# Finer loading of the late modulation rows, with the row-mean matmul and the row blocks of the attention phase rescheduled

A Trainium2 kernel in raw Bass, reviewed for correctness before it was run.

## The reference

~~~python
import jax, jax.numpy as jnp
from jax import lax
import numpy as np
D_MODEL = 2048
BATCH = 1
SEQ = 512
DEPTH = 1
GRID_W = 64
CTX_LEN = 256
EPS = 1e-6
N_MOD = 6
M_HEADS = 4
M_HEAD_DIM = 256
M_WIDTH = M_HEADS * M_HEAD_DIM
M_CHUNK = 64
M_GATES = 4 * M_HEADS
M_COLS = 4 * M_WIDTH + M_GATES
CV_WIDTH = D_MODEL - M_WIDTH
CV_KSIZE = 31
CV_COLS = 2 * CV_WIDTH
D_MIX = M_WIDTH + CV_WIDTH
N_COLS = M_COLS + CV_COLS
PEER_HEADS = 8
PEER_NKEYS = 128
PEER_EXPERTS = PEER_NKEYS * PEER_NKEYS
PEER_QDIM = 256
PEER_HALF = PEER_QDIM // 2
PEER_TOPK = 16
PEER_BLOCK = 128
kernel_name = 'hybrid_mlstm_conformer_peer_dit'
def rmsnorm(x, g):
    xf = x.astype(jnp.float32)
    y = xf * lax.rsqrt(jnp.mean(xf * xf, -1, keepdims=True) + EPS)
    return (y * g.astype(jnp.float32)).astype(x.dtype)
def layernorm(x, g, b):
    xf = x.astype(jnp.float32)
    mu = jnp.mean(xf, -1, keepdims=True)
    d = xf - mu
    y = d * lax.rsqrt(jnp.mean(d * d, -1, keepdims=True) + EPS)
    return (y * g.astype(jnp.float32) + b.astype(jnp.float32)).astype(x.dtype)
def modulate(h, shift, scale):
    return h * (1 + scale) + shift
def mlstm_scan(q, k, v, i_pre, f_pre):
    B, H, L, d = q.shape
    nc = L // M_CHUNK
    log_f = jax.nn.log_sigmoid(f_pre)
    def chunks(t):
        t = t.reshape(B, H, nc, M_CHUNK, *t.shape[3:])
        return jnp.moveaxis(t, 2, 0)
    xs = tuple(chunks(t) for t in (q, k, v, i_pre, log_f))
    causal = jnp.tril(jnp.ones((M_CHUNK, M_CHUNK), dtype=bool))
    def step(carry, inp):
        C, n, m = carry
        qb, kb, vb, ib, fb = inp
        b = jnp.cumsum(fb, -1)
        log_d = jnp.where(causal, b[..., :, None] - b[..., None, :] + ib[..., None, :], -jnp.inf)
        inter = b + m[..., None]
        m_row = jnp.maximum(inter, jnp.max(log_d, -1))
        w = jnp.exp(log_d - m_row[..., None])
        s_inter = jnp.exp(inter - m_row)
        qk = jnp.einsum('bhtd,bhsd->bhts', qb, kb) * w
        num = jnp.einsum('bhts,bhse->bhte', qk, vb) + s_inter[..., None] * jnp.einsum('bhtd,bhde->bhte', qb, C)
        den = jnp.sum(qk, -1) + s_inter * jnp.einsum('bhtd,bhd->bht', qb, n)
        h = num / jnp.maximum(jnp.abs(den), jnp.exp(-m_row))[..., None]
        b_last = b[..., -1]
        log_u = b_last[..., None] - b + ib
        m_new = jnp.maximum(b_last + m, jnp.max(log_u, -1))
        a = jnp.exp(b_last + m - m_new)
        u = jnp.exp(log_u - m_new[..., None])
        C_new = a[..., None, None] * C + jnp.einsum('bhs,bhsd,bhse->bhde', u, kb, vb)
        n_new = a[..., None] * n + jnp.einsum('bhs,bhsd->bhd', u, kb)
        return (C_new, n_new, m_new), h
    init = (jnp.zeros((B, H, d, d), jnp.float32), jnp.zeros((B, H, d), jnp.float32), jnp.zeros((B, H), jnp.float32))
    _, h = lax.scan(step, init, xs)
    return jnp.moveaxis(h, 0, 2).reshape(B, H, L, d)
def mlstm_bidir(pc, px, gate_bias, norm_w):
    p = jnp.concatenate([pc, px], 1).astype(jnp.float32)
    B, L, _ = p.shape
    q, k, v, o = [p[..., j * M_WIDTH:(j + 1) * M_WIDTH] for j in range(4)]
    gates = p[..., 4 * M_WIDTH:] + gate_bias.astype(jnp.float32)
    def heads(t):
        return t.reshape(B, L, M_HEADS, M_HEAD_DIM).transpose(0, 2, 1, 3)
    q = heads(q) * (M_HEAD_DIM ** -0.5)
    k = heads(k)
    v = heads(v)
    g = gates.reshape(B, L, 4, M_HEADS).transpose(2, 0, 3, 1)
    def rev(t):
        return jnp.concatenate([jnp.flip(t[:, :, :CTX_LEN], 2), jnp.flip(t[:, :, CTX_LEN:], 2)], 2)
    h_fwd = mlstm_scan(q, k, v, g[0], g[1])
    h_bwd = rev(mlstm_scan(rev(q), rev(k), rev(v), rev(g[2]), rev(g[3])))
    h = h_fwd + h_bwd
    h = h * lax.rsqrt(jnp.mean(h * h, -1, keepdims=True) + EPS)
    h = h.transpose(0, 2, 1, 3).reshape(B, L, M_WIDTH) * norm_w.astype(jnp.float32) * jax.nn.sigmoid(o)
    h = h.astype(pc.dtype)
    return h[:, :CTX_LEN], h[:, CTX_LEN:]
def conformer_conv(p, n_seq, seq_len, conv_w, conv_b, ln_g, ln_b):
    B, N, _ = p.shape
    u = p[..., :CV_WIDTH] * jax.nn.sigmoid(p[..., CV_WIDTH:])
    u = u.reshape(n_seq, seq_len, CV_WIDTH)
    y = lax.conv_general_dilated(u, conv_w[:, None, :], window_strides=(1,),
                                 padding=[(CV_KSIZE // 2, CV_KSIZE // 2)],
                                 dimension_numbers=('NWC', 'WIO', 'NWC'),
                                 feature_group_count=CV_WIDTH) + conv_b
    y = jax.nn.silu(layernorm(y, ln_g, ln_b))
    return y.reshape(B, N, CV_WIDTH)
def peer(h, w_query, sub_keys, u_emb, v_emb):
    B, N, D = h.shape
    t = h.reshape(B * N, D)
    T = t.shape[0]
    q = (t @ w_query).reshape(T, PEER_HEADS, 2, PEER_HALF)
    s = jnp.einsum('thpk,pnk->thpn', q, sub_keys).astype(jnp.float32)
    s_val, s_idx = lax.top_k(s, PEER_TOPK)
    cand = s_val[..., 0, :, None] + s_val[..., 1, None, :]
    cand_idx = s_idx[..., 0, :, None] * PEER_NKEYS + s_idx[..., 1, None, :]
    best, pos = lax.top_k(cand.reshape(T, PEER_HEADS, PEER_TOPK * PEER_TOPK), PEER_TOPK)
    expert = jnp.take_along_axis(cand_idx.reshape(T, PEER_HEADS, PEER_TOPK * PEER_TOPK), pos, -1)
    gate = jax.nn.softmax(best, -1).astype(t.dtype)
    nb = T // PEER_BLOCK
    def block(args):
        tb, eb, gb = args
        ub = jnp.take(u_emb, eb, axis=0)
        vb = jnp.take(v_emb, eb, axis=0)
        act = jax.nn.gelu(jnp.einsum('td,ted->te', tb, ub), approximate=False) * gb
        return jnp.einsum('te,ted->td', act, vb)
    out = lax.map(block, (t.reshape(nb, PEER_BLOCK, D),
                          expert.reshape(nb, PEER_BLOCK, PEER_HEADS * PEER_TOPK),
                          gate.reshape(nb, PEER_BLOCK, PEER_HEADS * PEER_TOPK)))
    return out.reshape(B, N, D)
def setup_inputs(seed: int = 0) -> dict:
    key = jax.random.key(seed)
    ks = jax.random.split(key, 24)
    D = D_MODEL
    def nrm(k, shape, s):
        return jax.random.normal(k, shape, jnp.float32) * s
    gate_base = jnp.concatenate([jnp.zeros((M_HEADS,), jnp.float32), jnp.linspace(3.0, 6.0, M_HEADS, dtype=jnp.float32),
                                 jnp.zeros((M_HEADS,), jnp.float32), jnp.linspace(3.0, 6.0, M_HEADS, dtype=jnp.float32)])
    return {
        'x': nrm(ks[0], (BATCH, SEQ, D), 1.0),
        'c': nrm(ks[1], (BATCH, D), 1.0),
        'ctx': nrm(ks[2], (BATCH, CTX_LEN, D), 1.0),
        'c_ctx': nrm(ks[3], (D,), 1.0),
        'w_mod': nrm(ks[4], (DEPTH, D, N_MOD * D), 0.5 * D ** -0.5),
        'b_mod': nrm(ks[5], (DEPTH, N_MOD * D), 0.02),
        'g_mix': 1.0 + nrm(ks[6], (DEPTH, D), 0.02),
        'g_ffn': 1.0 + nrm(ks[7], (DEPTH, D), 0.02),
        'w_in': nrm(ks[8], (DEPTH, D, N_COLS), D ** -0.5),
        'b_gate': gate_base + nrm(ks[9], (DEPTH, M_GATES), 0.1),
        'g_mhn': 1.0 + nrm(ks[10], (DEPTH, M_WIDTH), 0.02),
        'conv_w': nrm(ks[11], (DEPTH, CV_KSIZE, CV_WIDTH), CV_KSIZE ** -0.5),
        'conv_b': nrm(ks[12], (DEPTH, CV_WIDTH), 0.02),
        'cn_g': 1.0 + nrm(ks[13], (DEPTH, CV_WIDTH), 0.02),
        'cn_b': nrm(ks[14], (DEPTH, CV_WIDTH), 0.02),
        'w_out': nrm(ks[15], (DEPTH, D_MIX, D), D_MIX ** -0.5),
        'w_query': nrm(ks[16], (DEPTH, D, PEER_HEADS * PEER_QDIM), D ** -0.5),
        'sub_keys': nrm(ks[17], (DEPTH, 2, PEER_NKEYS, PEER_HALF), PEER_HALF ** -0.5),
        'u_emb': nrm(ks[18], (DEPTH, PEER_EXPERTS, D), D ** -0.5),
        'v_emb': nrm(ks[19], (DEPTH, PEER_EXPERTS, D), 1.0),
        'g_final': 1.0 + nrm(ks[20], (D,), 0.02),
    }
def reference(x, c, ctx, c_ctx, w_mod, b_mod, g_mix, g_ffn, w_in, b_gate, g_mhn, conv_w, conv_b,
              cn_g, cn_b, w_out, w_query, sub_keys, u_emb, v_emb, g_final):
    B, N, D = x.shape
    rows = N // GRID_W
    for l in range(DEPTH):
        need_ctx = l < DEPTH - 1
        mod_x = (jax.nn.silu(c) @ w_mod[l] + b_mod[l]).reshape(B, N_MOD, 1, D)
        mod_c = (jax.nn.silu(c_ctx)[None] @ w_mod[l] + b_mod[l]).reshape(1, N_MOD, 1, D)
        sh1, sc1, ga1, sh2, sc2, ga2 = [mod_x[:, j] for j in range(N_MOD)]
        csh1, csc1, cga1, csh2, csc2, cga2 = [mod_c[:, j] for j in range(N_MOD)]
        hx = modulate(rmsnorm(x, g_mix[l]), sh1, sc1)
        hc = modulate(rmsnorm(ctx, g_mix[l]), csh1, csc1)
        px = hx @ w_in[l]
        pc_m = hc @ w_in[l, :, :M_COLS]
        m_ctx, m_lat = mlstm_bidir(pc_m, px[..., :M_COLS], b_gate[l], g_mhn[l])
        cv_lat = conformer_conv(px[..., M_COLS:], B * rows, GRID_W, conv_w[l], conv_b[l], cn_g[l], cn_b[l])
        x = x + ga1 * (jnp.concatenate([m_lat, cv_lat], -1) @ w_out[l])
        x = x + ga2 * peer(modulate(rmsnorm(x, g_ffn[l]), sh2, sc2), w_query[l], sub_keys[l], u_emb[l], v_emb[l])
        if need_ctx:
            cv_ctx = conformer_conv(hc @ w_in[l, :, M_COLS:], B, CTX_LEN, conv_w[l], conv_b[l], cn_g[l], cn_b[l])
            ctx = ctx + cga1 * (jnp.concatenate([m_ctx, cv_ctx], -1) @ w_out[l])
            ctx = ctx + cga2 * peer(modulate(rmsnorm(ctx, g_ffn[l]), csh2, csc2), w_query[l], sub_keys[l], u_emb[l], v_emb[l])
    return rmsnorm(x, g_final)
_drawn_inputs = setup_inputs
def setup_inputs(seed=0):
    import zlib
    import numpy as np
    out = dict(_drawn_inputs(seed))
    spreads = {}
    factors = {'g_mix': 3.34,
     'g_mhn': 67.899,
     'conv_b': 4.159,
     'cn_g': 56.284,
     'cn_b': 60.404,
     'g_final': 23.435,
     'g_ffn': 11.752}
    for name, (base, spread) in spreads.items():
        noise = np.random.default_rng([zlib.crc32(name.encode()), seed]).standard_normal(out[name].shape)
        drawn = base * np.exp(spread * noise) if base else spread * noise
        out[name] = __import__('jax').numpy.asarray(drawn.astype(out[name].dtype))
    for name, factor in factors.items():
        out[name] = (out[name] * factor).astype(out[name].dtype)
    return out
~~~

## The kernel before

This version passed the check below.

Parts that the change does not touch are left out, as marked.

~~~python
import concourse.bass as bass
from concourse import mybir
from contextlib import ExitStack
F32 = mybir.dt.float32
F32R = mybir.dt.float32r
BF16 = mybir.dt.bfloat16
U32 = mybir.dt.uint32
ALU = mybir.AluOpType
ACT = mybir.ActivationFunctionType
AX = mybir.AxisListType
P = 128
D = 2048
KT = D // P
T = 512
C = 256
L = T + C
LT, CT = T // P, C // P
NB = 512
QT = KT // 4
GRID_W, ROWS = 64, T // 64
EPS = 1e-6
HEADS, HD = 4, 256
MW = HEADS * HD
GATES = 4 * HEADS
GATE0 = 4 * MW
CONV0 = GATE0 + GATES
CW = D - MW
CTILES = CW // P
TAPS = 31
PADW = GRID_W + TAPS - 1
PH, NK, TOPK = 8, 128, 16
SLOTS = PH * TOPK
BIG = 1e30
NEG = -3.0e38
U0 = 16
V0 = U0 + NK
CHUNK = 64
JD = LT - 1
TD = JD * P
CHUNKS = TD // CHUNK
GROUP = 4
GROUPS = NK // GROUP
PRE = 44
CHUNK_UNITS = 12
GROUPS_AT = (0, 0, 2, 1, 2, 1, 2, 2, 1, 2, 1, 2)
PAIRED, KV_R, WO_R = 8, 32, 48
SUMMED = 12
FIRST = 4
MOD1 = 8
MOD2 = (22, 23, 23, 8)
WO = tuple(n + 16 - SUMMED for n in MOD2)
WQ = tuple(n + 4 for n in WO)
# ... lines 53 to 64 left out
ROW_ORDER = (0, 1, 3, 2)
def rows_used_up(b, q):
    return 32 + WO_R + 4 * (b - SUMMED) + ROW_ORDER.index(q) + 1
BANK_ORDER = (0, 4, 1, 2, 5, 3)
CONV_TURN = 10
CONV_LAST = 40
def hybrid_layer(nc, x, c, ctx_in, c_ctx, w_mod, b_mod, g_mix, g_ffn, w_in, w_gate, b_gate, g_mhn, conv_w, conv_b,
                 cn_g, cn_b, w_out, w_query, keys_t, u_t, u_rows, v_t, v_rows, g_final, out):
    mod_dram = nc.dram_tensor("mod_rows", [4 * D], F32)
    part_dram = nc.dram_tensor("mod_row_parts", [4, 4 * D], F32)
    q_dram = nc.dram_tensor("q", [P, 8, T], F32)
    o_dram = nc.dram_tensor("sigmoid_o", [P, 8, T], F32)
    k_dram = nc.dram_tensor("k", [P, 8, L], F32)
    v_dram = nc.dram_tensor("v", [P, 6, HEADS, HD], F32)
    gate_dram = nc.dram_tensor("gate_table", [CHUNKS, NK, NK, CHUNK], F32)
    neuron_dram = nc.dram_tensor("neurons", [NK, NK, TD], F32)
    x2_dram = nc.dram_tensor("x_after_mixer", [T, D], F32)
    with ExitStack() as ctx:
        def sem(name):
            return ctx.enter_context(nc.semaphore(name))
        def region(name, words, stack=ctx):
            return stack.enter_context(nc.sbuf_tensor(name, [P, words], F32))
# ... lines 87 to 96 left out
        with ExitStack() as parts:
            ring_lo = region("ring_lo", 8192, parts)[:, :].rearrange("p (q w) -> p q w", q=4)
        R0 = region("ring", 8192)[:, :]
        with ExitStack() as mixer:
            low = region("low", 28696, mixer)
# ... lines 102 to 154 left out
        with ExitStack() as sweep:
# ... lines 156 to 163 left out
            ga2_last = region("ga2_last", NB, sweep)[:, :]
        ring = R0.rearrange("p (q k n) -> p q k n", q=4, n=NB)
        x_slot = [top[:, i * D:(i + 1) * D] for i in (0, 1, 2, 3, 2, 3)]
        first_w = top[:, 8192:12288].rearrange("p (s w) -> p s w", s=2)
# ... lines 168 to 179 left out
        UPW = ROWS * PADW
# ... lines 181 to 196 left out
        qT = low[:, 4096:8192].rearrange("p (f t) -> p f t", t=T)
        v_aug = low[:, 8192:14360].rearrange("p (s h e) -> p s h e", s=6, h=HEADS)
        probT = low[:, 14360:20504].rearrange("p (d s t) -> p d s t", d=2, t=T)
        row_buf_c = low[:, 21528:22552].rearrange("p (b n) -> p b n", b=2)
        kT = low[:, 22552:28696].rearrange("p (f t) -> p f t", t=L)
        oT = top[:, 0:4096].rearrange("p (f t) -> p f t", t=T)
        h_sum = top[:, 8216:12312].rearrange("p (j h e) -> p j h e", j=LT, h=HEADS)
        m_rows = row_place[0:64, :]
        g_col = col_place[:, 0:384].rearrange("p (s r) -> p s r", r=64)
# ... lines 206 to 242 left out
        bank = ctx.enter_context(nc.psum_tensor("bank", [P, 8, 512], F32))
# ... lines 244 to 255 left out
        csig_made = sem("csig_made")
        dve_a = sem("dve_a")
        crep_made = sem("crep_made")
        x_squared = sem("x_squared")
        modulated1 = sem("modulated1")
        h_hi = sem("h_hi")
        h_split = sem("h_split")
        whi_made = sem("whi_made")
        first_full = [sem(f"first_full{s}") for s in range(2)]
        wsplit_made = sem("wsplit_made")
        gate_split_made = sem("gate_split_made")
        kv_free = sem("kv_free")
        spill_stored = sem("spill_stored")
        ln_squared = sem("ln_squared")
        ln_std_made = sem("ln_std_made")
        gate_nat = sem("gate_nat")
        gate_clear = sem("gate_clear")
        gate_spread = sem("gate_spread")
        gate_turned = sem("gate_turned")
        qk_loaded = [sem(f"qk_loaded{h}") for h in range(HEADS)]
        row_full = [sem(f"row_full{h}") for h in range(2)]
        row_added = sem("row_added")
        row_taken = sem("row_taken")
        row_meaned = sem("row_meaned")
        v_loaded = [sem(f"v_loaded{h}") for h in range(HEADS)]
        o_loaded = sem("o_loaded")
        conv_hi = sem("conv_hi")
        conv_lo = sem("conv_lo")
        ht_hi = sem("ht_hi")
        ht_lo = sem("ht_lo")
        parts_loaded = sem("parts_loaded")
        rows_summed = sem("rows_summed")
        rows_stored = sem("rows_stored")
        x_rms = sem("x_rms")
        mod_bank_free = sem("mod_bank_free")
        h_made = sem("h_made")
        tr_full = sem("tr_full")
        tr_free = sem("tr_free")
        set_free = sem("set_free")
        glu_done = sem("glu_done")
        glu_used = sem("glu_used")
        conv_step = sem("conv_step")
        pass_full = sem("pass_full")
# ... lines 299 to 385 left out
        def weight_words(r):
            return first_w[:, r % 2, :] if r < FIRST else ring[:, ring_place(r)[0], :, :].rearrange("p k n -> p (k n)")
        def weight_rest(r):
            return first_lo[:, r % 2, :] if r < FIRST else ring_lo[:, ring_place(r)[0], :]
        def split_hi(act, r):
            if r < FIRST:
                act.wait_ge(first_full[r % 2], 16 * (r // 2 + 1))
            else:
                at, loads = ring_place(r)
# ... lines 395 to 404 left out
        def _(sp):
            def part(w, b, q):
                return w[b, q, :, :].rearrange("p (k n) -> p k n", n=NB)
            def load(at, src):
                sp.dma_start(ring[:, at, :, :], src).then_inc(quarter_full[at], 16)
            def weight_load(r, src):
                if r < FIRST + 3:
                    sp.wait_ge(quarter_used, row_used(28 + r % 3))
                elif r < WO_R:
# ... lines 414 to 422 left out
            def first_load(r):
                if r >= 2:
                    sp.wait_ge(quarter_used, weights_used(r - 2))
                sp.dma_start(first_w[:, r % 2, :], w_in[0, r, :, :]).then_inc(first_full[r % 2], 16)
            for i in range(8):
                for q in range(4):
                    if i:
                        sp.wait_ge(quarter_used, row_used(4 * i + q - 4))
                    load(q, part(w_mod, mod_block(i), q))
                if i == 0:
                    for t in range(LT):
# ... lines 434 to 436 left out
            def in_load(r):
                weight_load(r, part(w_in, r // 4, r % 4))
            def row_halves(r):
                b, q = r // 4, r % 4
                for h in range(2):
                    if r == 0:
                        sp.wait_ge(quarter_used, row_used(31))
                    else:
                        sp.wait_ge(row_added, 4 * (r - 1) + 2 * (h + 1))
                    sp.dma_start(ring[:, 3, 2 * h:2 * h + 2, :],
                                 part(w_mod, 8 + b, q)[:, 2 * h:2 * h + 2, :])\
                      .then_inc(row_full[h], 16)
            in_load(4)
            for i in range(LT, LT + CT):
                sp.wait_ge(tr_full, 4 * LT)
                x_load(i)
            in_load(5)
            in_load(6)
            row_halves(0)
            for r in range(1, 4 * PAIRED):
                row_halves(r)
                in_load(r + 6)
            late, weight = 4 * PAIRED, 4 * PAIRED + 6
            for halves, weights in ((1, 4), (1, 1), (1, 2), (4, 1), (3, 1), (3, 1), (3, 0)):
                for _ in range(halves):
                    row_halves(late)
                    late += 1
                for _ in range(weights):
                    in_load(weight)
                    weight += 1
            def row_load(b, q):
                if b > SUMMED:
                    sp.wait_ge(quarter_used, rows_used_up(b - 1, q))
                elif q < 3:
                    sp.wait_ge(quarter_used, weights_used(WO_R - 3 + q))
                else:
                    sp.wait_ge(row_added, 16 * SUMMED)
                load(q, part(w_mod, 8 + b, q))
            for q in ROW_ORDER[0:3]:
                row_load(SUMMED, q)
            sp.wait_ge(quarter_used, weights_used(WO_R - 1))
            sp.wait_ge(spill_stored, 16 * 6)
            def qk_load(h):
                sp.dma_start(qT[:, 2 * h:2 * h + 2, :], q_dram[:, 2 * h:2 * h + 2, :]).then_inc(qk_loaded[h], 16)
                sp.dma_start(kT[:, 2 * h:2 * h + 2, :], k_dram[:, 2 * h:2 * h + 2, :]).then_inc(qk_loaded[h], 16)
            def v_load_head(h):
                sp.dma_start(v_aug[:, :, h, 0:HD], v_dram[:, :, h, :]).then_inc(v_loaded[h], 16)
            qk_load(0)
            row_load(12, ROW_ORDER[3])
            qk_load(1)
            for q in ROW_ORDER:
                row_load(13, q)
            sp.wait_ge(spill_stored, 16 * 8)
            v_load_head(0)
            qk_load(2)
            for q in ROW_ORDER:
                row_load(14, q)
            v_load_head(1)
            qk_load(3)
            v_load_head(2)
            v_load_head(3)
            for q in ROW_ORDER:
                row_load(15, q)
            sp.wait_ge(gate_dve, 9)
            sp.dma_start(oT, o_dram[:, :, :]).then_inc(o_loaded, 16)
            for b in range(4):
                for q in range(4):
                    weight_load(WO_R + 4 * b + q, part(w_out, b, (q + 2) % 4))
            for r in range(U0):
                b, q = r // 4, r % 4
                if b == 0:
                    sp.wait_ge(quarter_used, weights_used(WO_R + 12 + q))
                    load(q, part(w_query, 0, q))
                else:
                    sp.wait_ge(split_made, 2 * (r - 3))
                    sp.dma_start(ring[:, q, :, :], part(w_query, b, q)).then_inc(quarter_full[q], 16)
            with sp.Fori(0, NK // 4) as i:
                for q in range(4):
                    sp.wait_ge(split_made, i * 8 + 2 * (U0 + q - 3))
                    sp.dma_start(ring[:, q, :, :].rearrange("p k n -> p (k n)"),
                                 u_t[bass.ds(i * 4 + q, 1), :, :].rearrange("a p n -> p (a n)"))\
                      .then_inc(quarter_full[q], 16)
            def v_load(unit, group, q):
                sp.wait_ge(split_made, unit * 2 + 2 * (V0 - 3))
                sp.dma_start(ring[:, q, :, :].rearrange("p k n -> p (k n)"),
                             v_t[bass.ds(group, 1), q, :, :].rearrange("g p n -> p (g n)"))\
                  .then_inc(quarter_full[q], 16)
# ... lines 524 to 568 left out
        def _(pool):
# ... lines 570 to 587 left out
            for r in range(WO_R):
# ... lines 589 to 613 left out
                if r == 31:
# ... lines 615 to 621 left out
                    pool.sem_inc(glu_done, 1)
            for h in range(HEADS):
                pool.wait_ge(s_copied, 6 * (h + 1))
                for s in range(6):
# ... lines 626 to 641 left out
            pool.wait_ge(mrow_stored[1], 16 * 3)
            pool.wait_ge(m_full, 2 * HEADS)
            pool.dma_start(row_parts[0:32, 0, :], part_dram[0, 0:2 * D].rearrange("(r n) -> r n", n=P))\
                .then_inc(parts_loaded, 16)
# ... lines 646 to 661 left out
            def rest_half(r, h):
                at = slice(h * 1024, (h + 1) * 1024)
                pool.wait_ge(hi_made, 2 * r + h + 1)
                nc.gpsimd.tensor_tensor(split[:, r % 2, 1, at].bitcast(F32R),
                                        ring[:, r % 4, :, :].rearrange("p k n -> p (k n)")[:, at],
                                        split[:, r % 2, 0, at], op=ALU.subtract).then_inc(split_made, 1)
            rest_half(0, 0)
# ... lines 669 to 693 left out
        def _(act):
# ... lines 695 to 753 left out
            def take_rows(b):
                act.wait_ge(row_added, 16 * (b + 1))
                if b >= 4:
                    act.wait_ge(mrow_stored[0], 16)
# ... lines 758 to 764 left out
            def store_late():
# ... lines 766 to 768 left out
                act.wait_ge(mrow_made, 3)
                act.dma_start(part_dram[:, PAIRED * NB:SUMMED * NB].rearrange("j (b n) -> b j n", b=4),
                              late_out[0:P:32, :].unsqueeze(1).to_broadcast([4, 4, NB])).then_inc(mrow_stored[0], 16)
            def copy_row(b, n, buf):
                act.wait_ge(quarter_used, rows_used_up(b, ROW_ORDER[3]))
                if b >= 14:
                    act.wait_ge(mrow_stored[b % 2], (16 * 3, 16 * 2)[b % 2])
# ... lines 776 to 876 left out
            for n in range(4):
                for q in range(4):
# ... lines 879 to 884 left out
                    if n == 0 and q == 2:
                        take_rows(PAIRED - 1)
                    if n == 1 and q == 1:
                        store_rows(1)
# ... lines 889 to 907 left out
            nc.scalar.activation(e_col, bank[:, 7, 0:256].rearrange("p (s r) -> p s r", r=64), ACT.Copy)\
                .then_inc(set_free, 1)
            for h in range(HEADS):
                for s in range(6):
                    act.wait_ge(s_full, 6 * h + s + 1)
# ... lines 913 to 935 left out
            def hi_half(q, h):
                at = slice(h * 1024, (h + 1) * 1024)
                nc.scalar.activation(split[:, q % 2, 0, at].bitcast(F32R),
                                     ring[:, q, :, :].rearrange("p k n -> p (k n)")[:, at], ACT.Copy)\
                    .then_inc(hi_made, 1)
            act.wait_ge(conv_done, 8)
            for f in range(CTILES):
                nc.scalar.activation(mix_hi[:, 8 + f, :].bitcast(F32R), convT[:, f, :], ACT.Copy)\
                    .then_inc(conv_hi, 1)
            act.wait_ge(p_made, 6 * HEADS)
            act.wait_ge(p_back_made, 6 * HEADS)
            split_hi(act, WO_R)
            split_hi(act, WO_R + 1)
# ... lines 949 to 1129 left out
        def _(dve):
# ... lines 1131 to 1189 left out
                nc.vector.tensor_tensor(weight_rest(r).bitcast(F32R), weight_words(r), weight_slot(r), ALU.subtract)\
                    .then_inc(wsplit_made, 1)
            def sum_rows(r):
                b, q = r // 4, r % 4
                rows = bank[:, 3 + 4 * (b % 2), :]
                if q == 0:
                    dve.wait_ge(set_free, b + 3)
                for kk in range(QT):
                    if kk % 2 == 0:
                        dve.wait_ge(row_full[kk // 2], 16 * (r + 1))
                    factor = c_silu[:, q * QT + kk:q * QT + kk + 1]
                    if q == 0 and kk == 0:
                        nc.vector.tensor_scalar(rows, ring[:, 3, kk, :], factor, None, ALU.mult).then_inc(row_added, 1)
                        continue
                    dve.wait_ge(row_added, 4 * r + kk)
                    nc.vector.scalar_tensor_tensor(rows, ring[:, 3, kk, :], factor, rows, ALU.mult, ALU.add)\
                        .then_inc(row_added, 1)
            def sum_late(r):
                b, q = r // 4, r % 4
                acc = late_acc[b - PAIRED]
                for kk in range(QT):
                    if kk % 2 == 0:
                        dve.wait_ge(row_full[kk // 2], 16 * (r + 1))
                    factor = c_silu[:, q * QT + kk:q * QT + kk + 1]
                    if q == 0 and kk == 0:
                        nc.vector.tensor_scalar(acc, ring[:, 3, kk, :], factor, None, ALU.mult).then_inc(row_added, 1)
                        continue
                    dve.wait_ge(row_added, 4 * r + kk)
                    nc.vector.scalar_tensor_tensor(acc, ring[:, 3, kk, :], factor, acc, ALU.mult, ALU.add)\
                        .then_inc(row_added, 1)
            turn_at = {}
            n = 0
            for t in range(CONV_TURN, WO_R):
                turn_at[n] = t
                n += {20: 2, 31: 3}.get(t, 6 if t < 4 * PAIRED else 14)
            def conv_turn(n):
                t = turn_at.get(n)
                if t is None:
                    return
                split_lo(t)
                if t - 5 < 4 * PAIRED:
                    sum_rows(t - 5)
            for r in range(CONV_TURN - 5):
                sum_rows(r)
# ... lines 1234 to 1320 left out
            for r in range(8):
                col = 32 * (r // HEADS) + r % HEADS
                last = nc.vector.tensor_tensor(pick[:, r, :].bitcast(F32R), ident[:, col:col + 1].to_broadcast([P, P]),
                                               ident[:, 64 + col:65 + col].to_broadcast([P, P]), ALU.add)
# ... lines 1325 to 1342 left out
            def head_square(h, j):
# ... lines 1344 to 1347 left out
                nc.vector.tensor_tensor_reduce(out=gate_w, in0=hs, in1=hs, scale=1.0, scalar=0.0,
                                               op0=ALU.mult, op1=ALU.add,
                                               accum_out=hssq[:, 4 * j + h:4 * j + h + 1])\
                    .then_inc(h_summed, 1)
            dve.wait_ge(set_free, 2 + PAIRED + 2)
            diagonals(0)
            for s in range(4):
                product(0, s)
            for h in range(HEADS):
                product(h, 4)
                product(h, 5)
                for j in range(LT):
                    if h:
                        head_square(h - 1, j)
                if h + 1 < HEADS:
                    diagonals(h + 1)
                for d in range(2):
                    for j in range(LT):
# ... lines 1366 to 1385 left out
                        nc.vector.scalar_tensor_tensor(hs, nb[:, 0:HD], inverse, hs, ALU.mult, ALU.add)\
                            .then_inc(num_free, 1)
                        if h + 1 < HEADS:
                            product(h + 1, j)
                        else:
# ... lines 1391 to 1394 left out
            dve.wait_ge(num_step, steps)
            for h in range(HEADS):
                for j in range(LT):
                    hs = h_sum[:, j, h, :]
# ... lines 1399 to 1429 left out
            def add_out(b, j):
                part = x2[:, j, b * NB:(b + 1) * NB]
                nc.vector.tensor_tensor(part, part, bank[:, 4 * (b % 2) + j, :], ALU.add).then_inc(wo_step, 1)
            for b in range(3):
                dve.wait_ge(quarter_used, weights_used(WO_R + 4 * b + 3))
# ... lines 1435 to 1469 left out
            for k in range(KT):
                dve.wait_ge(tr2_hi, k + 1)
                part = bank[:, k % 4, :]
                nc.vector.tensor_scalar(part, part, h2_scale[:, k:k + 1], h2_shift[:, k:k + 1], ALU.mult, ALU.add)\
                    .then_inc(h2_step, 1)
                dve.wait_ge(h2_step, k + 1)
                nc.vector.tensor_tensor(h2_lo[:, k, :, :].bitcast(F32R), part.rearrange("p (j t) -> p j t", j=LT),
                                        h2_hi[:, k, :, :], ALU.subtract).then_inc(tr2_free, 1)
                if k == 4:
# ... lines 1479 to 1640 left out
            def flush(unit, j):
                src = full_bank(unit, j)
                part = acc[:, j, (unit % 4) * NB:(unit % 4 + 1) * NB]
                if unit < 4:
                    nc.vector.tensor_copy(part, src).then_inc(sum_free, 1)
                    return
                dve.wait_ge(sum_free, JD * (unit - 4) + j + 1)
                nc.vector.tensor_tensor(part, part, src, ALU.add).then_inc(sum_free, 1)
            def merge(unit, j):
                q = unit % 4
                o = JD * q + j
                part = acc[:, j, q * NB:(q + 1) * NB]
                flush(unit, j)
                dve.wait_ge(sum_free, JD * unit + j + 1)
                nc.vector.tensor_tensor(part, part, ga2_part[q], ALU.mult).then_inc(merge_step, 1)
                dve.wait_ge(merge_step, 2 * o + 1)
                nc.vector.tensor_tensor(part, part, x2_dense[:, j, q * NB:(q + 1) * NB], ALU.add)\
                    .then_inc(merge_step, 1)
            def finish(j):
# ... lines 1660 to 1733 left out
        def _(pe):
# ... lines 1735 to 1752 left out
            def row_quarter(n, at, q, final=3):
                for j in range(QT):
                    last = mm(bank[32 * j:32 * j + 32, n, :], c_rep[:, q * QT + j, :], ring[:, at, j, :],
                              start=q == 0, stop=q == final, tile_position=(0, 32 * j))
                last.then_inc(quarter_used, 1)
# ... lines 1758 to 1783 left out
            def first_piece(r, kk, tiles=range(4)):
                k = r * QT + kk
                pe.wait_ge(wsplit_made, r + 1)
                pe.wait_ge(h_split, k + 1)
                for m in tiles:
                    last = mm3(bank[:, m, :], weight_parts(r, kk, slice(m * P, (m + 1) * P)), h_parts(k, slice(0, T)),
                               k == 0, k == KT - 1)
                if kk == QT - 1 and 3 in tiles:
                    last.then_inc(quarter_used, 1)
            for n in range(32):
# ... lines 1794 to 1808 left out
            first_piece(2, 3)
            for kk in range(QT):
                first_piece(3, kk)
            pe.wait_ge(mod_bank_free, 2 + 8)
            def row_unit(b, q, n):
                pe.wait_ge(quarter_full[q], 16 * (MOD2[q] + b - SUMMED + 1))
                row_quarter(n, q, q, ROW_ORDER[3])
            def mean_rows(g):
                pe.wait_ge(row_taken, 4 * (g + 1))
# ... lines 1818 to 1820 left out
                last.then_inc(row_meaned, 1)
            def mean_late():
                pe.wait_ge(row_added, 16 * SUMMED)
                pe.wait_ge(gate_nat, 2)
                for b in range(4):
                    last = mm(bank[32 * b:32 * b + 32, 7, :], mean_w[:, 0:32], late_acc[b], start=True, stop=True,
                              tile_position=(0, 32 * b))
                last.then_inc(row_meaned, 1)
            for j in range(1, PAIRED):
                par = j % 2
                pe.wait_ge(set_free, j + 1)
                for q in range(4):
                    r = 4 * j + q
                    pe.wait_ge(wsplit_made, r + 1)
                    for kk in range(QT):
                        k = q * QT + kk
                        if r in (5, 6):
                            pe.wait_ge(set_free, 3)
# ... lines 1839 to 1843 left out
                                pe.wait_ge(mrow_made, 1)
                            if k == 0 and j > 1 and m == 3:
                                pe.wait_ge(row_taken, j - 1)
                            last = mm3(bank[:, 4 * par + m, :], weight_parts(r, kk, slice(m * P, (m + 1) * P)),
                                       h_parts(k, slice(0, T)), k == 0, k == KT - 1)
                    last.then_inc(quarter_used, 1)
                    if r == 20:
                        pe.wait_ge(set_free, j + 2)
                        mean_rows(0)
            def context_part(r, kk, m, first_use=None):
                k, b = (r % 4) * QT + kk, 4 + m // 2
                if first_use:
                    first_use(b)
                return mm3(bank[:, b, (m % 2) * C:(m % 2 + 1) * C], weight_parts(r, kk, slice(m * P, (m + 1) * P)),
                           h_parts(k, slice(T, L)), k == 0 and m % 2 == 0, k == KT - 1 and m % 2 == 1)
            def kv_block(n):
                for q in range(4):
                    r = KV_R + 4 * n + q
                    pe.wait_ge(wsplit_made, r + 1)
                    for kk in range(QT):
                        k = q * QT + kk
                        seen = []
                        def first_use(b):
                            if k or b in seen:
                                return
                            seen.append(b)
                            if n:
                                pe.wait_ge(kv_free, 6 * (n - 1) + BANK_ORDER.index(b) + 1)
                            elif b >= 4:
                                pe.wait_ge(set_free, 2 + PAIRED)
                            elif b == 3:
                                pe.wait_ge(row_taken, PAIRED - 1)
                        if n < 2:
                            for m in range(4):
                                first_use(m)
                                mm3(bank[:, m, :], weight_parts(r, kk, slice(m * P, (m + 1) * P)),
                                    h_parts(k, slice(0, T)), k == 0, k == KT - 1)
                                if r > KV_R:
                                    last = context_part(r, kk, m, first_use)
                        else:
                            for b in BANK_ORDER:
                                first_use(b)
                                last = mm3(bank[:, b, :], h_parts(k, slice(b * P, (b + 1) * P)),
                                           weight_parts(r, kk, slice(0, NB)), k == 0, k == KT - 1)
                    if r == KV_R:
                        pe.wait_ge(set_free, 2 + PAIRED)
                        for kk in range(QT):
                            for m in range(4):
                                last = context_part(r, kk, m)
                    last.then_inc(quarter_used, 1)
                    if r == KV_R + 14:
                        mean_late()
                    if r == KV_R + 4:
                        mean_rows(1)
                    if r == KV_R + 8:
                        pe.wait_ge(mrow_made, 2)
                        norm_pass(1, ln_tile_sum)
                    if r == KV_R + 10:
                        norm_pass(CTILES + 2, ln_square_sum)
            def norm_pass(count, tile_sum):
                pe.wait_ge(ln_step, count)
                mm(bank[:, 6, :], mean_w, tile_sum, start=True, stop=True).then_inc(pass_full, 1)
            pe.wait_ge(h_split, 2 * KT)
            kv_block(0)
            kv_block(1)
            kv_block(2)
            pe.wait_ge(gate_split_made, 2)
            pe.wait_ge(ln_std_made, 1)
            for k in range(KT):
                w = [gate_split[:, h, k * GATES:(k + 1) * GATES] for h in range(2)]
                mm3(bank[0:GATES, 6, :], w, h_parts(k, slice(0, T)), k == 0, k == KT - 1)
                last = mm3(bank[0:GATES, 7, 0:C], w, h_parts(k, slice(T, L)), k == 0, k == KT - 1)
            last.then_inc(pass_full, 1)
            kv_block(3)
            pe.wait_ge(gate_dve, 9)
            for s in range(6):
                at = C + s * P if s < LT else (s - LT) * P
                nc.tensor.transpose(bank[:, 6, 64 * s:64 * s + 64], g_nat[:, at:at + P], ident[0:64, 0:64])
            pe.wait_ge(mrow_made, 3)
            for s in range(LT):
                last = nc.tensor.transpose(bank[:, 7, 64 * s:64 * s + 64], e_nat[:, s * P:(s + 1) * P],
                                           ident[0:64, 0:64])
            last.then_inc(pass_full, 1)
            pe.wait_ge(kv_free, 18 + BANK_ORDER.index(4) + 1)
            def row_block(b, order=ROW_ORDER):
                if b >= 14:
                    pe.wait_ge(mrow_made, b - 10)
                for q in order:
                    row_unit(b, q, 6 + b % 2)
            def head_scores(h):
                for d in range(2):
                    if h:
                        pe.wait_ge(w_made, 12 * h)
                    mm(bank[:, 2 + d, :], pick[:, HEADS * d + h, :].bitcast(F32R), m_split.bitcast(F32R), start=True,
                       stop=True).then_inc(m_full, 1)
                pe.wait_ge(qk_loaded[h], 32)
                for s in range(6):
                    n = 6 * h + s
                    if n >= 2:
                        pe.wait_ge(s_copied, n - 1)
                    for k in range(2):
                        last = mm(bank[:, s % 2, :], kT[:, 2 * h + k, s * P:(s + 1) * P], qT[:, 2 * h + k, :],
                                  start=k == 0, stop=k == 1)
                    last.then_inc(s_full, 1)
            for q in ROW_ORDER[0:3]:
                row_unit(12, q, 4)
            pe.wait_ge(kv_free, 24)
            pe.wait_ge(pick_made, 2)
            head_scores(0)
            row_unit(12, ROW_ORDER[3], 4)
            pe.wait_ge(set_free, 2 + PAIRED + 2)
            row_block(13, ROW_ORDER[0:3])
            for h in range(HEADS):
                if h + 1 < HEADS:
                    head_scores(h + 1)
                if h == 0:
                    row_block(13, ROW_ORDER[3:])
                if h == 1:
                    row_block(14)
                pe.wait_ge(v_loaded[h], 16)
                if h == 0:
                    pe.wait_ge(mrow_made, 4)
                for d in range(2):
                    pe.wait_ge((p_made, p_back_made)[d], 6 * (h + 1))
                    for j in range(LT):
                        n = 8 * h + 4 * d + j
                        keys = [4, 5] + [s for s in range(LT) if (s <= j if d == 0 else s >= j)]
                        if n >= 2:
                            pe.wait_ge(num_free, n - 1)
                        for i, s in enumerate(keys):
                            last = mm(bank[:, 4 + n % 2, 0:HD + 1], probT[:, d, s, j * P:(j + 1) * P],
                                      v_aug[:, s, h, :], start=i == 0, stop=i == len(keys) - 1)
                        last.then_inc(num_full, 1)
                if h == 2:
                    row_block(15)
            def mix_unit(r):
                b, q = (r - WO_R) // 4, (r - WO_R) % 4
                pe.wait_ge(wsplit_made, r + 1)
                def product(kk, j):
                    k = (q + 2) % 4 * QT + kk
                    at = slice(j * P, (j + 1) * P)
                    return mm3(bank[:, 4 * (b % 2) + j, :], [mix_hi[:, k, at], mix_lo[:, k, at]],
                               weight_parts(r, kk, slice(0, NB)), q == 0 and kk == 0, q == 3 and kk == 3)
                if r == WO_R + 15:
                    for j in range(LT):
                        for kk in range(QT):
                            last = product(kk, j)
                        last.then_inc(tile_full if j < LT - 1 else quarter_used, 1)
                    return
                for kk in range(QT):
                    for j in range(LT):
                        if r == WO_R + 4 and kk == 0 and j == 3:
                            pe.wait_ge(cols_made, 1)
                        last = product(kk, j)
                last.then_inc(quarter_used, 1)
            pe.wait_ge(s_copied, 24)
# ... lines 2000 to 2038 left out
            def query_unit(r):
                b, q = r // 4, r % 4
                for kk in range(QT):
                    if kk % 2 == 0:
                        pe.wait_ge(split_made, 2 * r + kk // 2 + 1)
                    k = q * QT + kk
                    if b == 0:
                        if k + 3 < KT:
# ... lines 2047 to 2147 left out
_INS = ['x', 'c', 'ctx', 'c_ctx', 'w_mod', 'b_mod', 'g_mix', 'g_ffn', 'w_in', 'w_gate', 'b_gate', 'g_mhn', 'conv_w',
        'conv_b', 'cn_g', 'cn_b', 'w_out', 'w_query', 'sub_keys', 'u_emb', 'u_rows', 'v_emb', 'v_rows', 'g_final']
_MADE = ('w_gate', 'u_rows', 'v_rows')
_IN_AT = (CONV0, CONV0 + CW, CONV0 + NB, CONV0 + CW + NB, 0, NB, 3 * MW, 3 * MW + NB, MW, MW + NB, 2 * MW, 2 * MW + NB)
def _parts(w):
    n = w.shape[1] // NB
    return w.reshape(4, QT, P, n, NB).transpose(3, 0, 2, 1, 4).reshape(n, 4, P, QT * NB)
def kernel(**inputs):
    import numpy as _np
# ... lines 2157 to 2162 left out
    laid['w_in'] = _parts(_np.concatenate([w_in[:, at:at + NB] for at in _IN_AT], axis=1))
    for name in ('w_mod', 'w_out', 'w_query'):
        laid[name] = _parts(laid[name][0])
    laid['v_rows'] = laid['v_emb'][0]
# ... lines 2167 to 2173 left out
    for name in _INS:
        a = _np.ascontiguousarray(laid[name])
        arrays[f"in_{name}"] = a
        args.append(nc.dram_tensor(f"in_{name}", a.shape, _mybir.dt.from_np(a.dtype), kind="ExternalInput").ap())
    args.append(nc.dram_tensor("out", (1, T, D), _mybir.dt.float32, kind="ExternalOutput").ap())
# ... lines 2179 to 2182 left out
~~~

## The change

The late modulation rows (32 to 47) are streamed into ring quarter 3 in four one-bank pieces instead of two halves. Each piece is reloaded as soon as the Vector engine has added the previous row's same piece, so the load runs closer behind the sum. The four completion semaphores are the existing `row_full` pair and the idle `first_full` pair. On the Tensor engine, `mean_late` moves into the last value-projection unit, and row blocks 13 to 15 each follow one head's numerators, so the engine waits less for rows.

~~~diff
--- before.py
+++ after.py
@@ -273,8 +273,9 @@
         gate_spread = sem("gate_spread")
         gate_turned = sem("gate_turned")
         qk_loaded = [sem(f"qk_loaded{h}") for h in range(HEADS)]
         row_full = [sem(f"row_full{h}") for h in range(2)]
+        late_full = row_full + first_full
         row_added = sem("row_added")
         row_taken = sem("row_taken")
         row_meaned = sem("row_meaned")
         v_loaded = [sem(f"v_loaded{h}") for h in range(HEADS)]
@@ -456,11 +457,16 @@
             for r in range(1, 4 * PAIRED):
                 row_halves(r)
                 in_load(r + 6)
             late, weight = 4 * PAIRED, 4 * PAIRED + 6
-            for halves, weights in ((1, 4), (1, 1), (1, 2), (4, 1), (3, 1), (3, 1), (3, 0)):
-                for _ in range(halves):
-                    row_halves(late)
+            def late_pieces(r):
+                b, q = r // 4, r % 4
+                for kk in range(QT):
+                    sp.wait_ge(row_added, 4 * (r - 1) + kk + 1)
+                    sp.dma_start(ring[:, 3, kk, :], part(w_mod, 8 + b, q)[:, kk, :]).then_inc(late_full[kk], 16)
+            for quarters, weights in ((1, 4), (1, 1), (1, 2), (4, 1), (4, 1), (5, 1)):
+                for _ in range(quarters):
+                    late_pieces(late)
                     late += 1
                 for _ in range(weights):
                     in_load(weight)
                     weight += 1
@@ -1207,10 +1213,9 @@
             def sum_late(r):
                 b, q = r // 4, r % 4
                 acc = late_acc[b - PAIRED]
                 for kk in range(QT):
-                    if kk % 2 == 0:
-                        dve.wait_ge(row_full[kk // 2], 16 * (r + 1))
+                    dve.wait_ge(late_full[kk], 16 * (r + 1 if kk < 2 else r + 1 - 4 * PAIRED + FIRST // 2))
                     factor = c_silu[:, q * QT + kk:q * QT + kk + 1]
                     if q == 0 and kk == 0:
                         nc.vector.tensor_scalar(acc, ring[:, 3, kk, :], factor, None, ALU.mult).then_inc(row_added, 1)
                         continue
@@ -1861,8 +1866,10 @@
                     r = KV_R + 4 * n + q
                     pe.wait_ge(wsplit_made, r + 1)
                     for kk in range(QT):
                         k = q * QT + kk
+                        if r == KV_R + 15 and kk == 1:
+                            mean_late()
                         seen = []
                         def first_use(b):
                             if k or b in seen:
                                 return
@@ -1890,10 +1897,8 @@
                         for kk in range(QT):
                             for m in range(4):
                                 last = context_part(r, kk, m)
                     last.then_inc(quarter_used, 1)
-                    if r == KV_R + 14:
-                        mean_late()
                     if r == KV_R + 4:
                         mean_rows(1)
                     if r == KV_R + 8:
                         pe.wait_ge(mrow_made, 2)
@@ -1924,12 +1929,12 @@
                 last = nc.tensor.transpose(bank[:, 7, 64 * s:64 * s + 64], e_nat[:, s * P:(s + 1) * P],
                                            ident[0:64, 0:64])
             last.then_inc(pass_full, 1)
             pe.wait_ge(kv_free, 18 + BANK_ORDER.index(4) + 1)
-            def row_block(b, order=ROW_ORDER):
+            def row_block(b):
                 if b >= 14:
                     pe.wait_ge(mrow_made, b - 10)
-                for q in order:
+                for q in ROW_ORDER:
                     row_unit(b, q, 6 + b % 2)
             def head_scores(h):
                 for d in range(2):
                     if h:
@@ -1951,16 +1956,11 @@
             pe.wait_ge(pick_made, 2)
             head_scores(0)
             row_unit(12, ROW_ORDER[3], 4)
             pe.wait_ge(set_free, 2 + PAIRED + 2)
-            row_block(13, ROW_ORDER[0:3])
             for h in range(HEADS):
                 if h + 1 < HEADS:
                     head_scores(h + 1)
-                if h == 0:
-                    row_block(13, ROW_ORDER[3:])
-                if h == 1:
-                    row_block(14)
                 pe.wait_ge(v_loaded[h], 16)
                 if h == 0:
                     pe.wait_ge(mrow_made, 4)
                 for d in range(2):
@@ -1973,10 +1973,10 @@
                         for i, s in enumerate(keys):
                             last = mm(bank[:, 4 + n % 2, 0:HD + 1], probT[:, d, s, j * P:(j + 1) * P],
                                       v_aug[:, s, h, :], start=i == 0, stop=i == len(keys) - 1)
                         last.then_inc(num_full, 1)
-                if h == 2:
-                    row_block(15)
+                if h + 1 < HEADS:
+                    row_block(13 + h)
             def mix_unit(r):
                 b, q = (r - WO_R) // 4, (r - WO_R) % 4
                 pe.wait_ge(wsplit_made, r + 1)
                 def product(kk, j):
~~~

## The check

The check is the build for the chip, then a run in the instruction-level simulator with its race detector on. The run must end, and the outputs must be finite and agree with the reference within bounds. The ways it can end:

A. it passes
B. a data race: two accesses to the same memory (SBUF, PSUM or DRAM) that nothing orders, a PSUM bank conflict among them
C. a semaphore race: a wait that different increments can meet, or an increment or clear that is not ordered with a wait and can change what the wait sees
D. deadlock or hang: instructions wait on each other for ever, whether the build finds the cycle, the simulator stops, or the run times out
E. NaN or inf turns up in an output or on the way
F. wrong values: finite, but they differ from the reference by more than the check allows
G. a read of memory that was never written or still holds another tile's data, or an access out of bounds
H. the build refuses the kernel: no space, an operand or instruction that the hardware rules do not allow, or a check of the builder such as low-precision accumulation
I. the chip stops the program with an error

## The review, before the run

**Piece buffers (`ring[:, 3, kk, :]`).** SP writes them and DVE reads them. `late_pieces` waits `row_added >= 4 * (r - 1) + kk + 1`, which is exactly row r-1's piece kk added. The overwrite is safe for every r from 32 to 47, including the first row after the halves. The later `row_load(12, 3)` still waits `row_added` 192.

**Semaphore counts.** `row_full[0]` and `row_full[1]` each hold 32 × 16 = 512 after rows 0 to 31. Row 32 then waits for 528, which agrees with `16 * (r + 1)`. Each `first_full` holds 32 after four first loads. Row 32 waits 16 × (33 − 32 + 2) = 48, which also agrees. The totals are right.

**Who can meet each wait.** Within the late rows, piece kk of r+1 is issued only after DVE has passed the wait for piece kk of r. Each semaphore therefore has one DMA in flight. The old `first_full` waits in `split_hi` lie far earlier and are ordered through `whi_made`, the DVE split and `row_added`.

**The handover from row 31 to row 32.** This is the doubtful place. Row 31 uses the old mapping: half 1, pieces 2 and 3, signals `row_full[1]`. Row 32 uses the new mapping: piece 1 signals `late_full[1]`, which is the same `row_full[1]`.
- SP issues row 32 piece 1 once `row_added >= 4 * 31 + 2 = 126`, when DVE has added pieces 0 and 1 of row 31.
- Up to there DVE has waited only on `row_full[0] >= 512` for row 31.
- Its wait `row_full[1] >= 512`, in `sum_rows(31)` at kk = 2, is still ahead.
- `row_full[1]` stands at 496 from rows 0 to 30. Two DMAs may now add to it: row 31's second half and row 32's piece 1.

Nothing orders row 32's increment after that wait. SP order does not, because SP never waits for the row-31 transfer. `in_load(37)` lies between them, but its slot concerns an earlier weight. The DVE runs `split_lo(36)` before `sum_rows(31)`, so that slot wait should not imply the second half has landed.

The Trainium skill ("DMA: Bandwidth & Descriptors") says DMAs on one issuing engine do not complete in order, and that two in flight on one semaphore can satisfy a wait before the first has fully landed. In practice the row-31 half is probably long finished, since conv steps separate row 30 from row 31. The ordering is nevertheless not proven, and a race detector judges the ordering. Piece 0 has no such trouble, since `row_added` 125 already implies `row_full[0] >= 512`.

**SP schedule.** Quarters sum to 1+1+1+4+4+5 = 16 and weights to 4+1+2+1+1+1 = 10, so loads reach weight 47. Weight 47 is now issued after row 47's pieces, which needs `row_added >= 188`. A DVE order with `split_lo(47)` before `sum_late(46)` would deadlock. That order is not shown, so a smaller risk remains, and it lies later in the run.

**`mean_late`.** It writes bank 7 while the value block accumulates in banks 0 to 5. It still waits `gate_nat` 2 and `row_added` 192. It now sits behind `wsplit_made` 48, which is safe if ACT splits weight 47 before `store_late`.

**Row blocks 13 to 15.** The order of `quarter_used` increments is unchanged, so `rows_used_up` holds. SP issues `v_load_head(0)` and `qk_load(2)` before block 14's loads. Block 14's loads need block 13, which now finishes after head 0. Heads 1 and 2 then find their loads issued. Banks 6 and 7 keep the `mrow_made` and `set_free` waits.

**Shapes and numerics.** Source and destination are both [128, 512] fp32, and the add order is unchanged.

**Least trust:** `late_full = row_full + first_full`, where index 1 changes meaning between row 31 and row 32.

A 0.20, B 0.04, C 0.62, D 0.11, E 0.005, F 0.01, G 0.005, H 0.005, I 0.005

Forecast: C.

## The result

The version failed with a semaphore race.

~~~text
SemaphoreRace: SP (I-325) increments semaphore 140:row_full1 from 512 to 528 and is not ordered after DVE (I-5967)'s wait for it >= 512, which can be met by SP (I-319) (incremented it to 512) and also by this update: on hardware the wait may pass after either.
~~~

## The repair

A later version passed the same check. Against the failing version:

~~~diff
--- before.py
+++ after.py
@@ -268,19 +268,19 @@
         spill_stored = sem("spill_stored")
         ln_squared = sem("ln_squared")
         ln_std_made = sem("ln_std_made")
         gate_nat = sem("gate_nat")
         gate_clear = sem("gate_clear")
         gate_spread = sem("gate_spread")
         gate_turned = sem("gate_turned")
         qk_loaded = [sem(f"qk_loaded{h}") for h in range(HEADS)]
         row_full = [sem(f"row_full{h}") for h in range(2)]
-        late_full = row_full + first_full
+        late_full = [row_full[0], first_full[0], row_full[1], first_full[1]]
         row_added = sem("row_added")
         row_taken = sem("row_taken")
         row_meaned = sem("row_meaned")
         v_loaded = [sem(f"v_loaded{h}") for h in range(HEADS)]
         o_loaded = sem("o_loaded")
         conv_hi = sem("conv_hi")
         conv_lo = sem("conv_lo")
         ht_hi = sem("ht_hi")
         ht_lo = sem("ht_lo")
@@ -1208,19 +1208,19 @@
                         nc.vector.tensor_scalar(rows, ring[:, 3, kk, :], factor, None, ALU.mult).then_inc(row_added, 1)
                         continue
                     dve.wait_ge(row_added, 4 * r + kk)
                     nc.vector.scalar_tensor_tensor(rows, ring[:, 3, kk, :], factor, rows, ALU.mult, ALU.add)\
                         .then_inc(row_added, 1)
             def sum_late(r):
                 b, q = r // 4, r % 4
                 acc = late_acc[b - PAIRED]
                 for kk in range(QT):
-                    dve.wait_ge(late_full[kk], 16 * (r + 1 if kk < 2 else r + 1 - 4 * PAIRED + FIRST // 2))
+                    dve.wait_ge(late_full[kk], 16 * (r + 1 - (kk % 2) * (4 * PAIRED - FIRST // 2)))
                     factor = c_silu[:, q * QT + kk:q * QT + kk + 1]
                     if q == 0 and kk == 0:
                         nc.vector.tensor_scalar(acc, ring[:, 3, kk, :], factor, None, ALU.mult).then_inc(row_added, 1)
                         continue
                     dve.wait_ge(row_added, 4 * r + kk)
                     nc.vector.scalar_tensor_tensor(acc, ring[:, 3, kk, :], factor, acc, ALU.mult, ALU.add)\
                         .then_inc(row_added, 1)
             turn_at = {}
             n = 0
~~~

## Which parts matter

Each of these was run through the same check:

- only the part of the repair at lines 277 to 277 (from `late_full = row_full + first_full`) of the failing version: deadlocked ("DeadlockException: Deadlock detected! / simulate(): machine quiescent with 46 timeline(s) still parked — deadlock: /   core 0 I-14162: parked on DeviceAcquire { device: Engine { engine: PE, component: WAIT_STAGE }, role: OTHER, parts: DeviceParts { mask: 65535, mode: 0 } }")
- only the part of the repair at lines 1217 to 1217 (from `dve.wait_ge(late_full[kk], 16 * (r + 1 if kk < 2 else r + 1 - 4 * PAIR`) of the failing version: failed with a semaphore race, as before

## Why

**The fault.** `late_full = row_full + first_full` makes `late_full[1]` the same semaphore as `row_full[1]`. For rows 0 to 31 that semaphore means "the second half, pieces 2 and 3, has landed". From row 32 on it means "piece 1 has landed". The meanings meet at the step from row 31 to row 32.

`row_halves(31)` is the last user of the old meaning. Each row adds 16, so rows 0 to 30 leave `row_full[1]` at 496 and row 31's second half takes it to 512. DVE waits for that 512 in `sum_rows(31)`, at `kk == 2`, with `dve.wait_ge(row_full[kk // 2], 16 * (r + 1))`.

`late_pieces(32)` releases piece 1 with `sp.wait_ge(row_added, 4 * (r - 1) + kk + 1)`, which is 4 × 31 + 1 + 1 = 126. DVE reaches 126 when it has added piece 1 of row 31, before its wait for 512. Nothing else shown places row 32's increment after that wait. The message says this: I-325 takes `row_full1` from 512 to 528 and is not ordered after DVE's wait for 512, which I-319 or I-325 can meet.

Before the change, row 32's second half waited for `row_added` 4 × 31 + 4 = 128, which lies after DVE's wait. The finer release moved the increment ahead of it.

**The repair.** The new list is `[row_full[0], first_full[0], row_full[1], first_full[1]]`.
- Piece 0 stays on `row_full[0]`. It is released at 125, after DVE's wait for `row_full[0]` 512 at `kk == 0`.
- Piece 2 now signals `row_full[1]`. It is released at 127, when DVE has added piece 2 of row 31 and so has passed the wait for 512.
- Pieces 1 and 3 use the `first_full` pair, which held 32 each after the four first loads and was last waited on far earlier.

This is a cure: the increment is now really ordered after the old wait.

The threshold line gives each index the count of its new semaphore. Even pieces wait for 16 × (r + 1), which is 528 at row 32. Odd pieces wait for 16 × (r + 1 − 30), which is 48 at row 32.

**What the parts show.** The list alone ended in a deadlock, with no semaphore race reported. With the old thresholds, `kk == 1` of row 32 makes DVE wait for `first_full[0]` >= 528. That semaphore can reach at most 32 + 16 × 16 = 288. In code order, DVE stops in `sum_late(32)` after piece 0, with `row_added` at 129. SP's piece 1 of row 33 comes later and needs 4 × 32 + 2 = 130, which only DVE can give. The printed line names a parked PE instruction; that it waits downstream of this is an inference.

The threshold line alone failed with the semaphore race as before, because row 32's piece 1 still signals `row_full[1]`. So the list removes the race, and the thresholds have to match it.

The moved `mean_late`, the row-block order and the new tuple of quarters and weights are kept in the passing version and have no part in this failure.

**Not settled.** The runs do not show whether any value would have been wrong; the tool reports the missing ordering.

## On a chip

Harm is possible, by the skill page "DMA: Bandwidth & Descriptors": when two DMAs in flight share a semaphore, early engine completions of the later one can fill the count, and DVE could then add row 30's bytes into the modulation row wherever row 31's pieces 2 and 3 had not landed. It needs row 31's half to be still in flight when row 32's piece 1 begins to complete, which the DVE work between rows 30 and 31 makes unlikely. No chip run is shown.

## The review in hindsight

The review was right in letter and in place. The step that decided it was comparing the release of the new DMA, `row_added >= 4 * 31 + 2 = 126`, with DVE's position at that moment, where the wait for `row_full[1] >= 512` "is still ahead". It then checked that piece 0 has no such trouble, which is why the repair can leave piece 0 on `row_full[0]`.

It could have gone one step further and seen that piece 2, released at 127, is the first piece that can safely take over `row_full[1]`. Its remaining doubt, a deadlock around `split_lo(47)` and `sum_late(46)`, did not materialise: the repaired version keeps that schedule and passes.

## What to carry to other kernels

When a stream changes granularity and keeps its semaphores, check the handover trip by itself: the first new increment on each semaphore must be released only after the consumer has passed its last old wait on it, or once the issuing engine is ordered, through its own wait or another engine's, after the old increments that this wait counts. Totals that agree on both sides do not show this, since here every threshold was correct and the race remained. Give each new piece a semaphore whose last old wait the consumer is proven, by the wait that releases the piece, to have passed, and change thresholds together with the mapping, since the mapping alone deadlocked here.
